# A change to a kernel

A Trainium2 kernel in Tile. Each change is traced through the code before it is run; then its result is given, and at the end why.

## The inputs

From the reference program:

~~~python
D_MODEL = 1024
BATCH = 1
SEQ = 1024
DEPTH = 1
GRID_W = 64
CTX_LEN = 256
D_BRANCH = D_MODEL // 2
NA_HEAD_DIM = 64
NA_HEADS = D_BRANCH // NA_HEAD_DIM
WIN_ROWS = 8
WIN_COLS = 16
Q_COLS = 16
BAND_COLS = min(Q_COLS + WIN_COLS, GRID_W)
SHORT_CONV_W = 3
CONF_CONV_W = 31
N_BRANCH = 3
EPS = 1e-6
NEG_INF = -1e30
A_Q = 0 * D_BRANCH
A_K = 1 * D_BRANCH
A_V = 2 * D_BRANCH
A_Z = 3 * D_BRANCH
B_B = 4 * D_BRANCH
B_C = 5 * D_BRANCH
B_V = 6 * D_BRANCH
B_Z = 7 * D_BRANCH
C_GLU = 8 * D_BRANCH
C_Z = 10 * D_BRANCH
GATES = 11 * D_BRANCH
D_IN = GATES + N_BRANCH * D_MODEL
kernel_name = 'hybrid_na_shortconv_conformer_dit'
_drawn_inputs = setup_inputs
def setup_inputs(seed: int = 0) -> dict:
    key = jax.random.key(seed)
    ks = jax.random.split(key, 20)
    def nrm(k, shape, scale):
        return jax.random.normal(k, shape, jnp.float32) * scale
    return {
        'x': nrm(ks[0], (BATCH, SEQ, D_MODEL), 1.0),
        'c': nrm(ks[1], (BATCH, D_MODEL), 1.0),
        'ctx': nrm(ks[2], (BATCH, CTX_LEN, D_MODEL), 1.0),
        'c_ctx': nrm(ks[3], (D_MODEL,), 1.0),
        'norm_g': 1.0 + nrm(ks[4], (DEPTH, D_MODEL), 0.05),
        'w_ada': nrm(ks[5], (DEPTH, D_MODEL, 3 * D_MODEL), D_MODEL ** -0.5),
        'b_ada': nrm(ks[6], (DEPTH, 3 * D_MODEL), 0.02),
        'w_in': nrm(ks[7], (DEPTH, D_MODEL, D_IN), D_MODEL ** -0.5),
        'q_norm_g': 1.0 + nrm(ks[8], (DEPTH, NA_HEAD_DIM), 0.05),
        'k_norm_g': 1.0 + nrm(ks[9], (DEPTH, NA_HEAD_DIM), 0.05),
        'rpb': nrm(ks[10], (DEPTH, NA_HEADS, 2 * WIN_ROWS - 1, 2 * WIN_COLS - 1), 0.1),
        'conv_short_w': nrm(ks[11], (DEPTH, SHORT_CONV_W, D_BRANCH), SHORT_CONV_W ** -0.5),
        'conv_conf_w': nrm(ks[12], (DEPTH, CONF_CONV_W, D_BRANCH), CONF_CONV_W ** -0.5),
        'conv_conf_b': nrm(ks[13], (DEPTH, D_BRANCH), 0.02),
        'ln_conf_g': 1.0 + nrm(ks[14], (DEPTH, D_BRANCH), 0.05),
        'ln_conf_b': nrm(ks[15], (DEPTH, D_BRANCH), 0.02),
        'w_out_a': nrm(ks[16], (DEPTH, D_BRANCH, D_MODEL), D_BRANCH ** -0.5),
        'w_out_b': nrm(ks[17], (DEPTH, D_BRANCH, D_MODEL), D_BRANCH ** -0.5),
        'w_out_c': nrm(ks[18], (DEPTH, D_BRANCH, D_MODEL), D_BRANCH ** -0.5),
        'w_o': nrm(ks[19], (DEPTH, D_MODEL, D_MODEL), D_MODEL ** -0.5),
    }
def setup_inputs(seed=0):
    import zlib
    import numpy as np
    out = dict(_drawn_inputs(seed))
    spreads = {}
    factors = {'ctx': 3.369,
     'q_norm_g': 8.0,
     'k_norm_g': 8.0,
     'rpb': 49.503,
     'conv_conf_b': 8.0,
     'ln_conf_g': 7.172,
     'ln_conf_b': 27.228}
    for name, (base, spread) in spreads.items():
        noise = np.random.default_rng([zlib.crc32(name.encode()), seed]).standard_normal(out[name].shape)
        drawn = base * np.exp(spread * noise) if base else spread * noise
        out[name] = __import__('jax').numpy.asarray(drawn.astype(out[name].dtype))
    for name, factor in factors.items():
        out[name] = (out[name] * factor).astype(out[name].dtype)
    return out
~~~

## The kernel

This version passes the check below. Parts that the changes do not touch are left out, as marked.

~~~python
from contextlib import ExitStack
import concourse.bass as bass
import concourse.tile as tile
from concourse import mybir
from concourse._compat import with_exitstack
from concourse.masks import make_identity
F32 = mybir.dt.float32
F32R = mybir.dt.float32r
BF16 = mybir.dt.bfloat16
AF = mybir.ActivationFunctionType
ALU = mybir.AluOpType
AX = mybir.AxisListType
PSUM = bass.MemoryType.PSUM
DRAM = bass.MemoryType.DRAM
P = 128
D = 1024
KT = 8
S = 1024
L = 256
EPS = 1e-6
HD = 64
IMG_W = 48
TYPE_OFF = (0, 288, 672)
MASK_N = 960
QB = 8
SPAN = 384
KINDS = ((TYPE_OFF[1], 3, 0, 0), (TYPE_OFF[0], 2, 0, SPAN), (TYPE_OFF[2] + 96, 2, 1, SPAN + 256))
FIRST_COL = (0, 8, 0)
BIAS_AT = (SPAN, 0, SPAN + 256)
SLOTS = 20
WARM = 10
NT = 2
ROWS = 15
LAG = 3
EARLY = 6
BEHIND = 4
RAW1 = 6
GATED = 6
CTX_AT = (8, 3, 3, 3)
CTX_ROWS = {5: 4, 4: 5, 3: 6, 2: 7, 1: 7, 0: 7}
@with_exitstack
def tile_hybrid(ctx: ExitStack, tc, x, xT, cx, cond, crow, ng, w_ada, b_ada, wqkv, wz,
# ... lines 43 to 45 left out
    cst = ctx.enter_context(tc.tile_pool(name="cst", bufs=1))
    hp_pool = ctx.enter_context(tc.tile_pool(name="hT", bufs=1, reuse_waits="tile"))
    edge = ctx.enter_context(tc.tile_pool(name="edge", bufs=1, side="right"))
    edge.tile([P, 32], F32, name="edge")
    rp = ctx.enter_context(tc.tile_pool(name="rp", bufs=6, side="right"))
    wctx = ExitStack()
    wp = wctx.enter_context(tc.tile_pool(name="w", bufs=9, side="right"))
    dram = ctx.enter_context(tc.tile_pool(name="dram", bufs=1, space=DRAM))
    mctx = ExitStack()
    ps_m = mctx.enter_context(tc.tile_pool(name="ps_m", bufs=2, space=PSUM))
    ps_q = mctx.enter_context(tc.tile_pool(name="ps_q", bufs=1, space=PSUM))
    small = cst.tile([P, 56], F32, name="pad0")
    ident = cst.tile([P, P], F32, name="ident")
    make_identity(nc, ident)
    half_neg = cst.tile([P, 8], F32, name="half_neg")
    pool.memset(half_neg, -0.5)
    def const(src, shape, name):
        t = cst.tile(shape, F32, name=name)
        nc.sync.dma_start(t, src)
        return t
    def rsqrt_mean(dst, ss, n, k):
        pool.tensor_scalar(out=dst, in0=ss, scalar1=1.0 / n, scalar2=EPS, op0=ALU.mult, op1=ALU.add)
        state["pow"] = pool.tensor_tensor(out=dst, in0=dst, in1=half_neg[:, :k], op=ALU.pow)
    def split_chunk(src, n, lo_eng, raw=None):
        wp = state["wp"]
        if raw is None:
            raw = wp.tile([P, 384], F32, tag="wr", name="wr", bufs=3)
            nc.sync.dma_start(raw[:, :n], src)
        hi = wp.tile([P, 384], F32R, tag="wh", name="wh")
        act.copy(hi[:, :n], raw[:, :n])
        lo = wp.tile([P, 384], F32R, tag="wl", name="wl")
        lo_eng.tensor_tensor(out=lo[:, :n], in0=raw[:, :n], in1=hi[:, :n].bitcast(F32), op=ALU.subtract)
        return hi, lo
    def load_w(src, kts, lo_eng):
        parts = []
        for k0 in range(0, kts, 3):
            n = min(3, kts - k0)
            hi, lo = split_chunk(src[:, k0 * P : (k0 + n) * P], n * P, lo_eng)
            for i in range(n):
                parts.append((hi[:, i * P : (i + 1) * P], lo[:, i * P : (i + 1) * P]))
        return parts
    def mm3(ps, terms):
        n = len(terms)
        for i, (ah, al, bh, bl) in enumerate(terms):
            pe.matmul(ps, ah, bh, start=i == 0, stop=False)
            pe.matmul(ps, ah, bl, start=False, stop=False)
            pe.matmul(ps, al, bh, start=False, stop=i == n - 1)
    def qkv_weights(hp):
        return [split_chunk(wqkv[hp, :, k * 384 : (k + 1) * 384], 384, (dve, pool)[k % 2]) for k in range(KT)]
    vd = [dram.tile([S, P], F32, name=f"vd{i}") for i in range(4)]
    yad = [dram.tile([P, S], F32, name=f"yad{i}") for i in range(4)]
    ud = [dram.tile([P, S], F32, name=f"ud{i}") for i in range(4)]
    zad = [dram.tile([P, S], F32, name=f"zad{i}") for i in range(4)]
    zbd = [dram.tile([P, S], F32, name=f"zbd{i}") for i in range(4)]
    ysd = [dram.tile([P, S], F32, name=f"ysd{i}") for i in range(4)]
    zcd = [dram.tile([P, S], F32, name=f"zcd{i}") for i in range(4)]
    cvd = [dram.tile([P, S], F32, name=f"cvd{i}") for i in range(4)]
    gd = [dram.tile([P, S], F32, name=f"gd{i}") for i in range(3 * KT)]
    td = [[dram.tile([P, 512], F32, name=f"td{i}{j}") for j in range(4)] for i in range(4)]
    ZA, BG, CG, BV, BZ, CA, CGL, CZ, GT = 0, 4, 8, 12, 16, 20, 24, 28, 32
# ... lines 106 to 108 left out
    def pairs():
        g = iter(gate_no)
        two_gates = lambda: ("gate", next(g), next(g))
        for i in range(4):
            if i % 2 == 0:
                yield "bz", i, i + 1
            yield "b_start", i, None
            yield two_gates()
            yield "b_end", i, next(g)
        for i in range(4):
            yield ("cz", i, i + 1) if i % 2 == 0 else ("za", i - 1, i)
            yield two_gates()
    plan = list(pairs())
    whole_groups = (0, 10)
    ahead_of = [n for n in range(len(plan)) if n not in whole_groups]
    last_gates = gate_no[20:]
    def lead(n):
        kind, i, _ = plan[n]
        return {"bz": BZ, "b_start": CG, "gate": GT, "b_end": BG, "cz": CZ, "za": ZA}[kind] + i
    state = {"wp": wp}
    qg8 = cst.tile([P, 1], F32, name="qg8")
    kgn = cst.tile([P, 1], F32, name="kgn")
    def qkv(hp, w=None, cts=None, first=(), mid=None):
        w = w or qkv_weights(hp)
        qT = a1.tile([P, QB, P], F32, tag="qT", name="qT")
        kT = a1.tile([P, 8, P], F32, tag="kT", name="kT")
        kcT = a1.tile([P, L], F32, tag="kcT", name="kcT")
        tms = []
        def image(ts):
            for t in ts:
# ... lines 139 to 141 left out
                else:
                    ps = ps_m.tile([P, 512], F32, tag="m", name="ps")
                    mm3(ps[:, :384], [(hcols(0, k, sl), hcols(1, k, sl), w[k][0], w[k][1]) for k in range(KT)])
                tm = a1.tile([P, 256], F32, tag="tm", name="tm", bufs=5)
                raw = a1.tile([P, 384], F32, tag="raw", name="raw", bufs=3)
# ... lines 147 to 150 left out
                if t % 4 == 3:
                    hf = t // 4
                    ps = ps_q.tile([P, 512], F32, tag="q", name="psq")
# ... lines 154 to 157 left out
                    ps = ps_q.tile([P, 512], F32, tag="q", name="psk")
# ... lines 159 to 163 left out
        def values():
            vb = a1.tile([P, 8, P], F32, tag="vb", name="vb")
            vsrc = vd[hp].rearrange("(r j c) d -> j r c d", r=16, j=8, c=8)
            for j in range(8):
                state["vb"] = nc.sync.dma_start(vb[:, j, :], vsrc[j])
            return vb
        def context():
            if not state["vc"]:
                a1.tile([P, 2 * L], F32R, tag="cht", name="cht", bufs=4)
            state["vc"] = 1
            vc = [a1.tile([P, 2, P], F32R, tag=f"vc{h}", name="vc") for h in range(2)]
            pc = [ps_m.tile([P, 512], F32, tag="m", name="psc"), ps_q.tile([P, 512], F32, tag="q", name="psc")]
            for k in range(KT):
                if cts:
                    cht = cts[k // 2][:, k % 2]
                else:
                    cht = a1.tile([P, 2 * L], F32R, tag="cht", name="cht", bufs=4)
# ... lines 181 to 188 left out
            pst_ = ps_q.tile([P, 512], F32, tag="q", name="pskc")
            raws = []
            for t in range(2):
                tm = a1.tile([P, 256], F32, tag="tm", name="tmc", bufs=5)
                raw = a1.tile([P, 384], F32, tag="raw", name="rawc", bufs=3)
# ... lines 194 to 199 left out
            for t, raw in enumerate(raws):
                for h in range(2):
# ... lines 202 to 204 left out
                    act.copy(hi, src)
                    with tc.issue_after(state["kc"][0].ins):
                        pool.tensor_tensor(out=lo, in0=src, in1=hi.bitcast(F32), op=ALU.subtract)
            return vc
# ... lines 209 to 217 left out
        state[hp] = (qT, kT, kcT, vb, vc)
    def norm(ps, dst, n):
        sq = a1.tile([P, 256], F32, tag="sqh", name="sqh", bufs=1)
        state["sq"] = act.activation(sq[:, : n * HD], ps, AF.Square)
        ss = cst.tile([P, 4], F32, tag="ssh", name="ssh", bufs=3)
        state["red"] = dve.tensor_reduce(out=ss[:, :n], in_=sq[:, : n * HD].rearrange("p (h d) -> p h d", d=HD), axis=AX.X, op=ALU.add)
        rsqrt_mean(ss[:, :n], ss[:, :n], HD, n)
        dve.tensor_tensor(out=dst.rearrange("p (h d) -> p h d", d=HD), in0=ps.rearrange("p (h d) -> p h d", d=HD),
                          in1=ss[:, :n].rearrange("p (h o) -> p h o", o=1).broadcast_to([P, n, HD]), op=ALU.mult)
    hlf = [[hp_pool.tile([P, 2, 512], F32R, name=f"ha{k}") for k in range(KT)]]
    def hcols(part, k, sl):
        o = sl.start // 512
        return hlf[o][k][:, part, sl.start - o * 512 : sl.stop - o * 512]
    chd = dram.tile([KT, P, 2 * L], F32, name="chd")
    def tmp(name="tmp"):
        return rp.tile([P, 512], F32, tag="tmp", name=name)
    mkd = dram.tile([2, P, MASK_N], F32, name="mkd")
    rpd = dram.tile([8, HD, 16, IMG_W], F32, name="rpd")
    def eight_columns():
        nc.sync.dma_start(mkd.rearrange("w (h c) n -> h w (c n)", c=8), mask.rearrange("h (r w c) n -> (h r) w (c n)", w=2, c=8))
        nc.sync.dma_start(rpd.rearrange("a (r c) k m -> (a r) (c k m)", c=8),
                          rpbs.rearrange("a (r w c) k m -> w (a r) (c k m)", w=2, c=8)[0])
    a1ctx = ExitStack()
    a1 = a1ctx.enter_context(tc.tile_pool(name="a1", bufs=1))
    A_t = cst.tile([P, KT, 2], F32, name="A_t")
    state["vc"] = 0
    B_t = cst.tile([P, KT, 2], F32, name="B_t")
    def glu(i):
        for _ in glu_steps(i, lambda src: load_w(src, KT, pool), lambda name: ps_m.tile([P, 512], F32, tag="m", name=name)):
            pass
# ... lines 248 to 263 left out
    with tc.tile_pool(name="st", bufs=1) as st, tc.tile_pool(name="ps_t", bufs=1, space=PSUM) as pst:
        zr = rp.tile([P, 512], F32R, tag="tmp", name="zr")
        dve.tensor_copy(zr, half_neg[:, 0:1].broadcast_to([P, 512]))
        warm = pst.tile([P, 512], F32, tag="t", name="warm", bufs=NT)
        for i in range(WARM):
            pe.matmul(warm, zr[:, :P], zr, start=True, stop=True)
        def row4k(name, dt=F32):
            return st.tile([P, D], dt, tag="row", name=name, bufs=ROWS)
        def four(t):
            return t.rearrange("p (a b n) -> p a b n", a=2, b=2)
        def two(t):
            return t.rearrange("p (a n) -> p a n", a=2)
        cond_t = const(cond, [P, KT, 2], "cond_t")
        cst.tile([P, KT, 2], F32, name="sig")
        act.activation(cond_t, cond_t, AF.Silu)
        def silu_rows(i):
            r = st.tile([P, D], F32, name=("sc", "sc1")[i])
            for h in range(2):
                ps = pst.tile([P, 512], F32, tag="t", name="c_ps", bufs=NT)
                for k in range(4):
                    pe.transpose(out=ps[:, k * P : k * P + P], in_=cond_t[:, 4 * h + k, i : i + 1].broadcast_to([P, P]), identity=ident)
                if i:
                    act.copy(r[:, B512[h]], ps)
                else:
                    dve.tensor_copy(r[:, B512[h]], ps)
            return four(r)
        def load_w_ada(k):
            ws = []
            for j in (1, 0):
                w = four(hp_pool.tile([P, D], F32, tag=f"hb{7 - 2 * k - j}", name="wada") if 2 * k + j < EARLY else row4k("wada"))
                nc.sync.dma_start(w, four(w_ada[j, k]))
                ws.append(w)
            return ws
        def load_x(src, t, x_):
            nc.sync.dma_start(x_, four(src[t * P : (t + 1) * P, :]))
            return x_
        def normed(xt, eng=dve):
            sq = st.tile([P, 2, 2, 256], BF16, tag="sq", name="sq")
            n = state["x"] = state.get("x", -1) + 1
            ss, rs = small[:, n : n + 1], small[:, 10 + n : 11 + n]
            act.activation(sq, xt, AF.Square, accum_out=ss)
            rsqrt_mean(rs, ss, D, 1)
            if eng is act:
                act.activation(xt, xt, AF.Identity, scale=rs)
            else:
                eng.tensor_scalar(out=xt, in0=xt, scalar1=rs, scalar2=None, op0=ALU.mult)
            return xt
        def modulated(k, tiles, i, hi, lo, on=act, sub=dve):
            n = len(tiles) * P
            pt = pst.tile([P, 512], F32, tag="t", name="xT_ps", bufs=NT)
            for j, xt in enumerate(tiles):
                pe.transpose(out=pt[:, j * P : (j + 1) * P], in_=xt[:, k // 4, k % 4 // 2, k % 2 * P : k % 2 * P + P], identity=ident)
            a, b = A_t[:, k, i : i + 1], B_t[:, k, i : i + 1]
            act.activation(hi, pt[:, :n], AF.Identity, bias=b, scale=a)
            xh = st.tile([P, 512], F32, tag="xh", name="xh", bufs=3)
            if on is act:
                act.activation(xh[:, :n], pt[:, :n], AF.Identity, bias=b, scale=a)
            else:
                dve.tensor_scalar(out=xh[:, :n], in0=pt[:, :n], scalar1=a, scalar2=b, op0=ALU.mult, op1=ALU.add)
            sub.tensor_tensor(out=lo, in0=xh[:, :n], in1=hi.bitcast(F32), op=ALU.subtract)
        sc = silu_rows(0)
        ng_t = const(ng, [P, KT], "ng_t")
        b_t = const(b_ada, [P, 24], "b_t")
        b1 = cst.tile([P, KT], F32, name="b1")
        pool.tensor_scalar(out=b1, in0=b_t[:, 8:16], scalar1=1.0, scalar2=None, op0=ALU.add)
        x0 = [load_x(x, t, four(a1.tile([P, D], F32, tag=("qT", "kT", "vb")[t], name="xt")) if t < 3 else four(row4k("xt"))) for t in range(4)]
        wa = [load_w_ada(0)]
        scx = silu_rows(1)
        first = [ps_m.tile([P, 512], F32, tag="m", name="ps") for t in range(2)]
        first += [pst.tile([P, 512], F32, tag="k", name="ps", bufs=3) for t in range(3)]
        first.append(ps_q.tile([P, 512], F32, tag="q", name="ps"))
        dx = small[:, 36:52].rearrange("p (k j) -> p k j", j=2)
        w0 = []
        def image_ada(k):
            junk = st.tile([P, 2, 2, 256], BF16, tag="junk", name="junk", bufs=1)
            da = small[:, 20 + 2 * k : 22 + 2 * k]
            for j in range(2):
                dve.scalar_tensor_tensor(out=junk, in0=wa[k][j], scalar=1.0, in1=sc, op0=ALU.mult, op1=ALU.mult,
                                         accum_out=da[:, j : j + 1])
            dve.tensor_scalar(out=A_t[:, k, 0:1], in0=da[:, 0:1], scalar1=b1[:, k : k + 1], scalar2=ng_t[:, k : k + 1], op0=ALU.add, op1=ALU.mult)
            state["ada"] = dve.tensor_scalar(out=B_t[:, k, 0:1], in0=da[:, 1:2], scalar1=b_t[:, k : k + 1], scalar2=None, op0=ALU.add)
        def ctx_ada(i):
            k, j = i // 2, i % 2
            junk = st.tile([P, 2, 2, 256], BF16, tag="junk", name="junk", bufs=1)
            dve.scalar_tensor_tensor(out=junk, in0=wa[k][j], scalar=1.0, in1=scx, op0=ALU.mult, op1=ALU.mult, accum_out=dx[:, k, j : j + 1])
        image_ada(0)
        for xt in x0:
            normed(xt)
        x1 = []
        def outer(k, ts):
            for t in ts:
                o, sl = first[t][:, :384], slice(t * P, t * P + P)
                pe.matmul(o, hcols(0, k, sl), w0[k][0], start=k == 0, stop=False)
                pe.matmul(o, hcols(0, k, sl), w0[k][1], start=False, stop=False)
                pe.matmul(o, hcols(1, k, sl), w0[k][0], start=False, stop=k == KT - 1)
        gated = []
        def load_rows(src, quarters=None):
            if quarters:
                hi, lo = ([t[:, i] for t in quarters[2 * n : 2 * n + 2] for i in range(2)] for n in range(2))
            else:
                hi, lo = ([t[:, o : o + 256] for o in range(0, D, 256)] for t in (row4k("ghi", F32R), row4k("glo", F32R)))
            for o in range(4):
                raw = wp.tile([P, 384], F32, tag="wr", name="wr", bufs=3)
                state["rows"] = nc.sync.dma_start(raw[:, :256], src[:, o * 256 : o * 256 + 256])
                act.copy(hi[o], raw[:, :256])
                dve.tensor_tensor(out=lo[o], in0=raw[:, :256], in1=hi[o].bitcast(F32), op=ALU.subtract)
            return [(hi[k // 2][:, k % 2 * P : k % 2 * P + P], lo[k // 2][:, k % 2 * P : k % 2 * P + P]) for k in range(KT)]
        hlf.append([])
        def second(k):
            hlf[1].append(hp_pool.tile([P, 2, 512], F32R, tag=f"hb{k}", name=f"hb{k}"))
            modulated(k, x1, 0, hcols(0, k, slice(512, 768)), hcols(1, k, slice(512, 768)))
            outer(k, (4, 5))
        for k in range(KT):
            raw = tmp("wraw")[:, :384]
            nc.sync.dma_start(raw, wqkv[0, :, k * 384 : k * 384 + 384])
            if k:
                wa.append(load_w_ada(k))
                image_ada(k)
            w0.append([wp.tile([P, 384], F32R, tag=t, name=t) for t in ("wh", "wl")])
            act.copy(w0[k][0], raw)
            with tc.issue_after(state["ada"].ins):
                dve.tensor_tensor(out=w0[k][1], in0=raw, in1=w0[k][0].bitcast(F32), op=ALU.subtract)
            modulated(k, x0, 0, hcols(0, k, B512[0]), hcols(1, k, B512[0]))
            outer(k, range(4))
            with tc.issue_after(state["ada"].ins):
                for i in CTX_ROWS:
                    if CTX_ROWS[i] == k:
                        ctx_ada(i)
            if k == 1:
                x1 += [normed(load_x(x, t, four(row4k("xt"))), act) for t in (4, 5)]
            if k >= LAG:
                second(k - LAG)
            if k == GATED:
                gated.append(load_rows(wz[CGL], [a1.tile([P, 2, 256], F32R, tag="cht", name="grow", bufs=4) for _ in range(4)]))
            if k == KT - 1:
                x2 = [normed(load_x(x, t, four(row4k("xt"))), act) for t in (6, 7)]
        for k in range(KT - LAG, KT):
            second(k)
        late = [i ^ 1 for i in range(2 * KT) if i ^ 1 not in CTX_ROWS]
# ... lines 403 to 406 left out
        def rest_image():
            for k in range(KT):
                modulated(k, x2, 0, hcols(0, k, slice(768, S)), hcols(1, k, slice(768, S)), (act, dve)[k % 2])
                with tc.issue_after(state["ada"].ins):
                    for i in late[: 1 + k % 2]:
                        ctx_ada(late.pop(0))
        rest_image()
        xc = [normed(load_x(cx, t, four(row4k("xt"))), (dve, act)[t]) for t in range(2)]
        pool.tensor_tensor(out=A_t[:, :, 1], in0=dx[:, :, 0], in1=b1, op=ALU.add)
        pool.tensor_tensor(out=A_t[:, :, 1], in0=A_t[:, :, 1], in1=ng_t, op=ALU.mult)
        pool.tensor_tensor(out=B_t[:, :, 1], in0=dx[:, :, 1], in1=b_t[:, :8], op=ALU.add)
        ch0 = []
        def context_h():
            for k in range(0, KT, 2):
                c = two(row4k("ch0", F32R))
                for i in range(2):
                    modulated(k + i, xc, 1, c[:, i, :L], c[:, i, L:], dve, pool)
                state["chd"] = nc.sync.dma_start(chd[k : k + 2].rearrange("k p n -> p k n"), c.bitcast(F32))
                ch0.append(c)
        def middle():
            g = glu_steps(0, lambda src: gated.pop() if gated else load_rows(src), lambda name: pst.tile([P, 512], F32, tag="k", name=name, bufs=3))
            for c in (0, 1, 0):
                context_h() if c else next(g, None)
            with tc.issue_after(state["rows"].ins):
                eight_columns()
        w1raw = []
        for k in range(0, RAW1, 2):
            r = row4k("w1raw")
            nc.sync.dma_start(r[:, :768], wqkv[1, :, k * 384 : k * 384 + 768])
            w1raw += [r[:, :384], r[:, 384:768]]
# ... lines 437 to 439 left out
    with tc.tile_pool(name="at", bufs=1, reuse_waits="tile") as at, \
            tc.tile_pool(name="ps_s", bufs=1, space=PSUM) as ps_s, \
            tc.tile_pool(name="ps_p", bufs=2, space=PSUM) as ps_p:
        mk = at.tile([P, 768], BF16, name="mk")
        o = 0
        for src, j, w, _ in KINDS:
# ... lines 446 to 450 left out
        for h in range(2):
            t = at.tile([P, SPAN + 512], F32, name=f"bias{h}")
            with tc.issue_after(state["kc"][0].ins):
                pool.memset(t, 1e30)
            biases.append(t)
        qlz = []
        for h in range(2):
            t = at.tile([P, QB, P], F32R, name=f"qlz{h}")
            with tc.issue_after(state["kc"][0].ins):
                pool.memset(t[HD - h * HD : P - h * HD].bitcast(F32), 0.0)
            qlz.append(t)
        phl = [at.tile([P, SLOTS, P], F32R, name=n) for n in ("phi", "plo")]
        def stacks(hp, h):
# ... lines 464 to 466 left out
            qd = at.tile([P, QB, P], F32R, tag=f"qd{h}", name="qd")
            ql = qlz[h]
            ks = at.tile([P, 8, P], F32R, tag=f"ks{h}", name="ks")
            kc = at.tile([P, L], F32R, tag=f"kc{h}", name="kc")
            vs = at.tile([P, 8, P], F32R, tag=f"vs{h}", name="vs")
# ... lines 472 to 481 left out
        def bias_of(head):
            t = biases[head % 2]
            for r0 in (0, 6):
                img = at.tile([P, 320], F32, tag="img", name="img", bufs=2)[:, : 6 * IMG_W].rearrange("p (r m) -> p r m", m=IMG_W)
# ... lines 486 to 497 left out
        def near(b):
            return max(0, b - 1), min(QB, b + 2)
        def scores(b0, qd, ql, ks, kc, bias):
            sc = ps_s.tile([P, 2, L], F32, tag="sc", name="sc")
            mn = cst.tile([P, 8], F32, tag="mn", name="mn", bufs=4)
            pts = []
            for i in range(2):
                pe.matmul(sc[:, i], qd[:, b0 + i], kc, start=True, stop=False)
                pe.matmul(sc[:, i], ql[:, b0 + i], kc, start=False, stop=True)
            dve.tensor_reduce(out=mn[:, 0:2], in_=sc, axis=AX.X, op=ALU.min)
            for i in range(2):
                b = b0 + i
# ... lines 510 to 512 left out
                sl = ps_s.tile([P, 512], F32, tag="sl", name="sl")
                pe.matmul(sl[:, :n], qd[:, b], ks[:, j0:j1], start=True, stop=False)
                pe.matmul(sl[:, :n], ql[:, b], ks[:, j0:j1], start=False, stop=True)
                pt = at.tile([P, SPAN + L], F32, tag="pt", name="pt", bufs=4)
                pl, pc = pt[:, SPAN - n : SPAN], pt[:, SPAN:]
                dve.tensor_tensor_reduce(pl, sl[:, :n], bias[:, o : o + n], 1.0, mn[:, i : i + 1], ALU.add, ALU.min, mn[:, 2 + i : 3 + i])
                e = act.activation(pc, sc[:, i], AF.Exp, bias=mn[:, 2 + i : 3 + i], scale=-1.0, accum_out=mn[:, 4 + 2 * i : 5 + 2 * i])
                act.activation(pl, pl, AF.Exp, bias=mn[:, 2 + i : 3 + i], scale=-1.0, accum_out=mn[:, 5 + 2 * i : 6 + 2 * i])
                pts.append((pt, n))
            state.setdefault("exp", e)
# ... lines 523 to 527 left out
        def turned(srcs, hi, lo, dims):
            pp = ps_p.tile([P, 512], F32, tag="pp", name="pp")
            for c, src in enumerate(srcs):
                pe.transpose(out=pp[:, c * P : c * P + P], in_=src, identity=ident)
            v = pp[:, : len(srcs) * P].rearrange("p (c n) -> p c n", c=dims)
            act.copy(hi, v)
            dve.tensor_tensor(out=lo, in0=v, in1=hi.bitcast(F32), op=ALU.subtract)
        def attend(hp):
            ya = at.tile([P, 16, 64], F32, tag="ya", name="ya", bufs=1)
            for h in range(2):
                bias = bias_of(2 * hp + h)
                with tc.issue_after(state["exp"].ins) if hp == 0 and h else ExitStack():
                    qd, ql, ks, kc, vs, vc = stacks(hp, h)
                hs = slice(h * HD, h * HD + HD)
                os = slice(HD - h * HD, P - h * HD)
                for half in range(2):
                    q0, k0 = 4 * half, 3 * half
                    py = ps_s.tile([P, 512], F32, tag="py", name="py")
                    sent = []
                    def weigh(w, s0, s1, o, last=False):
                        for part in phl:
                            state["py"] = pe.matmul(py[:, o * P : (o + s1 - s0) * P], w, part[:, s0:s1].rearrange("p s n -> p (s n)"),
                                                    start=not sent, stop=last and part is phl[1], skip_group_check=True)
                            sent.append(1)
                    def keys(j):
                        a, b = max(q0, j - 1), min(q0 + 4, j + 2)
                        s0 = 2 * (j - k0) + a - q0
                        weigh(vs[:, j], s0, s0 + b - a, a - q0)
# ... lines 556 to 578 left out
        def quarter_bank():
            state["qb"] = state.get("qb", 0) + 1
            if state["qb"] % 3 == 0:
                return ps_q.tile([P, 512], F32, tag="q", name="qps")
            return ps_m.tile([P, 512], F32, tag="m", name="qps")
        def quarter_part(part, n, w, ps):
# ... lines 585 to 592 left out
            if part == 0:
                p1d[n] = dst = dram.tile([P, 512], F32, name=f"p1d{n}")
# ... lines 595 to 598 left out
            else:
                c11d[n] = dst = dram.tile([P, 512], F32, name=f"c11d{n}")
                act.copy(t, ps)
            nc.sync.dma_start(dst, t)
        def first_quarters(ns):
            begun = None
            for n in (*ns, None):
                new = None
                if n is not None:
                    new = n, load_w(wz[lead(n)], KT, pool), quarter_bank()
                    quarter_part(0, *new)
                if begun:
                    quarter_part(1, *begun)
                begun = new
        def h_sums(j):
            def whole(o, k):
                t = tmp("hsum")
                pool.tensor_tensor(out=t, in0=hlf[o][k][:, 0].bitcast(F32), in1=hlf[o][k][:, 1].bitcast(F32), op=ALU.add)
                return t
            def less(i, a, b):
                pool.tensor_tensor(out=b, in0=a, in1=b, op=ALU.subtract)
                nc.sync.dma_start(td[i][j], b)
# ... lines 621 to 626 left out
            less(3, b21, t1)
        with tc.issue_after(state["kc"][0].ins), tc.issue_after(state["kc"][1].ins), tc.issue_after(state["kc"][2].ins):
            attend(0)
        for hp in range(4):
# ... lines 631 to 650 left out
    tp = ctx.enter_context(tc.tile_pool(name="tp", bufs=1, reuse_waits="tile"))
    sctx = ExitStack()
    sp = sctx.enter_context(tc.tile_pool(name="sp", bufs=1, reuse_waits="tile"))
# ... lines 654 to 657 left out
    def s512(name, tag="s", bufs=5, dt=F32):
        return sp.tile([P, 512], dt, tag=tag, name=name, bufs=bufs)
    def split(hi, lo, src, eng):
        act.copy(hi, src)
        eng.tensor_tensor(out=lo, in0=src, in1=hi.bitcast(F32), op=ALU.subtract)
    def sub(eng, dst, a, b):
        eng.tensor_tensor(out=dst, in0=a, in1=b, op=ALU.subtract)
    def pair(t):
        return t[:, 0], t[:, 1]
# ... lines 667 to 669 left out
    T = [[pair(tp.tile([P, 2, 512], F32R, tag=f"T{i}", name=f"T{i}", bufs=4)) for j in range(4)] for i in (1, 2, 3)]
    T4 = [pair(hlf[1][j]) for j in range(4)]
    def load_t(blocks, i):
        for j in range(4):
            hi, lo = blocks[j]
            nc.sync.dma_start(lo.bitcast(F32), td[i][j])
            split(hi, lo, lo.bitcast(F32), dve)
# ... lines 677 to 679 left out
    for ct in (BZ, BZ + 1):
        r = sp.tile([P, S], F32, tag="y", name="wry", bufs=2)
# ... lines 682 to 687 left out
    for src in (early[0], early_s[1]):
        ahead.append([s512(n, "hs", 4, F32R) for n in ("ah", "al")])
        split(*ahead[-1], src, dve)
    with tc.issue_after(state["py"].ins):
        first_quarters(ahead_of[-BEHIND:])
    mctx.close()
    wctx.close()
    gctx = ExitStack()
    wq = ctx.enter_context(tc.tile_pool(name="wq", bufs=1, side="right", reuse_waits="tile"))
    pctx = gctx
    ps_g = gctx.enter_context(tc.tile_pool(name="ps_g", bufs=5, space=PSUM, reuse_waits="tile"))
    ps_h = gctx.enter_context(tc.tile_pool(name="ps_h", bufs=1, space=PSUM, reuse_waits="tile"))
    ps_c = gctx.enter_context(tc.tile_pool(name="ps_c", bufs=1, space=PSUM, reuse_waits="tile"))
    def desk(name):
        return ps_h.tile([P, 512], F32, tag="h", name=name)
    def bank(name):
        return ps_g.tile([P, 512], F32, tag="g", name=name)
    def conv_steps():
        for i in range(4):
            u = sp.tile([P, 1056], F32, tag="upad", name="upad", bufs=2)
# ... lines 708 to 710 left out
            acc = ps_c.tile([P, S], F32, tag="cv", name="cv")
# ... lines 712 to 723 left out
    def conv_step(n):
        for _ in range(n):
            next(conv, None)
    def wsplit(src, eng):
        hi = wq.tile([P, 512], F32R, tag="wh", name="wh", bufs=8)
        lo = wq.tile([P, 512], F32R, tag="wl", name="wl", bufs=8)
        split(hi, lo, src, eng)
        return hi, lo
    def product(ps, w, blocks, first, last):
        for j in range(4):
            ks = slice(j * P, j * P + P)
            wh, wl = w[0][:, ks], w[1][:, ks]
            bh, bl = blocks[j]
            pe.matmul(ps, wh, bh, start=first and j == 0, stop=False, skip_group_check=True)
            pe.matmul(ps, wh, bl, start=False, stop=False, skip_group_check=True)
            pe.matmul(ps, wl, bh, start=False, stop=last and j == 3, skip_group_check=True)
    def add(ps, t, name):
        o = tmp(name)
        dve.tensor_tensor(out=o, in0=ps, in1=t, op=ALU.add)
        return o
    def ev(name):
        return sp.tile([P, 512], F32, tag="ev", name=name, bufs=4)
    def raw_rows():
        state["wr"] = state.get("wr", 0) + 1
        if state["wr"] % 4 == 0:
            return sp.tile([P, D], F32, tag="wrs", name="wrs")
        return wq.tile([P, D], F32, tag="wr", name="wr", bufs=3)
    def group(ct0, ct1, use0, use1, raw=None, sums=None, wa=None, wf=None, n=None):
        p1 = s512("p1", "hs", 4)
        if not raw:
            raw = []
            if n is not None:
                nc.sync.dma_start(p1, p1d[n])
            for ct in (ct0, ct1):
# ... lines 758 to 768 left out
        if n is None:
            a = bank("ga")
            product(a, wa or wsplit(a11, pool), B11, True, True)
            act.copy(p1, a)
        else:
# ... lines 774 to 808 left out
    def of(kind, name, dt=F32R):
        tag = homes[kind][turn[kind] % len(homes[kind])]
        turn[kind] += 1
        if tag[0] == "T":
            return tp.tile([P, S], dt, tag=tag, name=name, bufs=4)
        return hp_pool.tile([P, S], dt, tag=tag, name=name)
    def loaded_y(i, name):
        hi, lo = of("yb", name), of("yb", name)
        nc.sync.dma_start(lo.bitcast(F32), ysd[i])
        for b in range(2):
            split(hi[:, B512[b]], lo[:, B512[b]], lo[:, B512[b]].bitcast(F32), dve)
        return hi, lo
    def a_load(i):
        hi, lo = (of(("ya1", "ya0")[i // 2], "ya") for _ in range(2))
        nc.sync.dma_start(hi.bitcast(F32), yad[i])
        nc.sync.dma_start(lo.bitcast(F32), zad[i])
        return hi, lo
    def a_result(hi, lo):
        for b in range(2):
            sl = B512[b]
            t = tmp("yz")
            pool.tensor_tensor(out=t, in0=hi[:, sl].bitcast(F32), in1=lo[:, sl].bitcast(F32), op=ALU.mult)
            split(hi[:, sl], lo[:, sl], t, pool)
            yield
    yb_s, cv, wnext = [], [], {}
    def w_raw(br, dm):
        r = wq.tile([P, D], F32, tag="wr", name="wro", bufs=3)
        for n in range(2):
            nc.sync.dma_start(r[:, B512[n]], wout[br, dm + n])
        for n in range(2):
            wnext[br, dm + n] = r[:, B512[n]]
    def cut(w):
        return [(w[0][:, k * P : k * P + P], w[1][:, k * P : k * P + P]) for k in range(w[0].shape[-1] // P)]
    def w_merge(br, dm):
        if (br, dm) not in wnext:
            w_raw(br, dm)
        w = wnext[br, dm]
        if not isinstance(w, list):
            w = cut(wsplit(w, dve if dm % 2 else pool))
            wnext[br, dm] = w
        return w
    def last_two(cts, uses):
        raw, sums = [], []
        for n, (ct0, ct1) in enumerate(cts):
            r = []
            for ct in (ct0, ct1):
                t = sp.tile([P, S], F32, tag="y", name="wry", bufs=2) if n else wq.tile([P, D], F32, tag="wr", name="wr", bufs=3)
# ... lines 856 to 859 left out
        def s_(n, a, b, op, name):
            t = s512(name)
            pool.tensor_tensor(out=t, in0=a, in1=b, op=op)
            return t
# ... lines 864 to 909 left out
    def run(*args, **kw):
        g = group(*args, **kw)
        next(g)
        if open_:
            next(open_.pop(), None)
        next(g)
        open_.append(g)
    def gate_out(i):
        def use(b, t):
            o = tmp("gate") if b == 0 else t
            act.activation(o, t, AF.Tanh, scale=0.5)
            nc.sync.dma_start(gd[i][:, B512[b]], o)
        return use
    def silu_out(dst):
        def use(b, t):
            o = tmp("silu")
            act.activation(o, t, AF.Silu)
            nc.sync.dma_start(dst[:, B512[b]], o)
        return use
    def b_start(n, i):
        u = sp.tile([P, 1026], F32, tag="bu", name="bu", bufs=1)
# ... lines 931 to 933 left out
        def meet(b, t):
            if b == 0 and b not in held and n not in c11d:
                c = tmp("c11")
                act.copy(c, t)
                t = c
            if b in held:
                pool.tensor_tensor(out=u[:, 1 + b * 512 : 513 + b * 512], in0=held[b], in1=t, op=ALU.mult)
            held[b] = t
        run(CG + i, BV + i, meet, meet, n=ahead_n(n))
        return u
    def ahead_n(n):
        return n if n in p1d else None
    def b_end(n, i, g, u):
        y = sp.tile([P, S], F32, tag="y", name="by", bufs=2)
        act.activation(y, u[:, 0:S], AF.Identity, scale=cs_t[:, i, 0:1])
        for j in (1, 2):
            dve.scalar_tensor_tensor(out=y, in0=u[:, j : j + S], scalar=cs_t[:, i, j : j + 1], in1=y, op0=ALU.mult, op1=ALU.add)
        def last(b, t):
            z = ev("zb")
            nc.sync.dma_start(z, zbd[i][:, B512[b]])
            (pool if b or n in c11d else dve).tensor_tensor(out=z, in0=t, in1=z, op=ALU.mult)
            pool.tensor_tensor(out=z, in0=z, in1=y[:, B512[b]], op=ALU.mult)
            nc.sync.dma_start(ysd[i][:, B512[b]], z)
        run(BG + i, GT + g, last, gate_out(g), n=ahead_n(n))
    for n, (kind, i, j) in enumerate(plan):
# ... lines 959 to 965 left out
        else:
            ct, dst = {"bz": (BZ, zbd), "za": (ZA, zad), "cz": (CZ, zcd)}[kind]
            if n == 0:
                kw.update(raw=early, sums=early_s, wa=ahead[0], wf=ahead[1])
            run(ct + i, ct + j, silu_out(dst[i]), silu_out(dst[j]), **kw)
    next(open_.pop(), None)
    conv_step(200)
    rest = last_gates
# ... lines 974 to 977 left out
    bp = ctx.enter_context(tc.tile_pool(name="bp", bufs=1, reuse_waits="tile"))
    ps_x = ctx.enter_context(tc.tile_pool(name="ps_x", bufs=6, space=PSUM, reuse_waits="tile"))
    ps_l = ctx.enter_context(tc.tile_pool(name="ps_l", bufs=2, space=PSUM, reuse_waits="tile"))
    def big(name, n=S, dt=F32):
        return bp.tile([P, n], dt, tag="big", name=name, bufs=8)
    lng_t = const(lng, [P, 4], "lng_t")
    lnb_t = const(lnb, [P, 4], "lnb_t")
    ones = bp.tile([P, P], F32, name="ones")
    onesr = bp.tile([P, P], F32R, name="onesr")
    pool.memset(ones, 1.0)
    act.copy(onesr, ones)
    def loaded(src, name, t=None):
        t = big(name) if t is None else t
        nc.sync.dma_start(t, src)
        return t
    mt = [None] * KT
    M11, M21, M22, MT1, MT2, MT3, MT4, t4 = ([None] * 4 for _ in range(8))
    def halves(t):
        return t[:, :512], t[:, 512:]
    def part(blocks, j, kind, src):
        blocks[j] = halves(of(kind, "mb"))
        split(*blocks[j], src, dve)
    def merge(br, ys, beside=lambda dm, b: None):
        for dm in range(KT):
# ... lines 1002 to 1005 left out
            for b in range(2):
                sl = B512[b]
                ps = ps_x.tile([P, 512], F32, tag="x", name="ops") if dm or br != 1 else ps_l.tile([P, 512], F32, tag="l", name="ops")
# ... lines 1009 to 1018 left out
    def blocks(dm, b, ps):
# ... lines 1020 to 1033 left out
        else:
            M22[j] = halves(hp_pool.tile([P, S], F32R, tag=f"ha{dm}", name="mb"))
# ... lines 1036 to 1043 left out
    gate = cst.tile([P, KT], F32, name="gate")
    def ltmp(name):
        return bp.tile([P, 512], F32, tag="ltmp", name=name, bufs=2)
    def col_sums(src_fn, res):
        for b in range(2):
            ps = ps_l.tile([P, 512], F32, tag="l", name="sums")
            ready = []
            def total(i, hi, lo):
                pe.matmul(ps, onesr, hi, start=i == 0, stop=False)
                pe.matmul(ps, onesr, lo, start=False, stop=i == 3)
            for i in range(4):
                s = src_fn(i, b)
                hi = bp.tile([P, 512], F32R, tag="lnh", name="lnh", bufs=3)
                lo = bp.tile([P, 512], F32R, tag="lnl", name="lnl", bufs=3)
                split(hi, lo, s, dve)
                ready.append((i, hi, lo))
                if i:
                    total(*ready.pop(0))
                yield
            total(*ready.pop(0))
            res.append(ps)
    def square(i, b):
        t = ltmp("sq")
        act.activation(t, cv[i][:, B512[b]], AF.Square)
        return t
    def norm_steps():
# ... lines 1070 to 1077 left out
        var = cst.tile([P, KT], F32, name="var")
        for b in range(2):
            for t in range(4):
                j = ltmp("junk")
                dve.tensor_tensor_reduce(j[:, :P], sums[b][:, t * P : (t + 1) * P], ident, 1.0, 0.0, ALU.mult, ALU.add,
                                         var[:, b * 4 + t : b * 4 + t + 1])
# ... lines 1084 to 1098 left out
        for b in range(2):
            ps = ps_l.tile([P, 512], F32, tag="l", name="rstd")
# ... lines 1101 to 1115 left out
    def gate_steps():
        cr = big("cr")
        nc.sync.dma_start(cr, crow[0:1, :].broadcast_to([P, D]))
        crs = big("crs")
        act.activation(crs, cr, AF.Silu)
        for k in range(KT):
            gw = big("gw")
            nc.sync.dma_start(gw, w_ada[2, k])
            yield
            dve.tensor_tensor_reduce(gw, gw, crs, 1.0, 0.0, ALU.mult, ALU.add, gate[:, k : k + 1])
        dve.tensor_tensor(out=gate, in0=gate, in1=b_t[:, 16:24], op=ALU.add)
        dve.tensor_scalar(out=gate, in0=gate, scalar1=0.5, scalar2=None, op0=ALU.mult)
# ... lines 1128 to 1130 left out
    def a_steps():
        for i in range(4):
            yield from a_result(*a_parts[i])
            ya_s.append(a_parts[i])
    asteps = a_steps()
    def beside_b(dm, b):
        if dm < 2:
            a_parts.append(a_load(2 * dm + b))
        else:
            next(asteps, None)
        for _ in range(3 if dm > 1 else 0):
            next(steps, None)
        if dm > 2 or dm + b == 3:
            next(gsteps, None)
    def beside_a(dm, b):
        for _ in range(2):
            next(steps, None)
# ... lines 1148 to 1154 left out
    def m_splits(j):
        with tc.issue_after(state["fin"].ins):
            t2, t3 = halves(mt[j])
            for blk, src in ((MT2, t2), (MT3, t3), (MT4, t4[j])):
                blk[j] = halves(hp_pool.tile([P, S], F32R, tag=f"ha{j}", name="mb") if blk is MT4 else of("yb", "mb"))
                ps = ps_l.tile([P, 512], F32, tag="l", name="copy")
                act.copy(ps, src)
                split(*blk[j], ps, dve)
    def fin_bank(name):
        return ps_x.tile([P, 512], F32, tag="x", name=name)
    def w_sum(name, a, b, op):
        state["ws"] = state.get("ws", 0) + 1
        t = bp.tile([P, 512], F32, tag=("lnh", "lnl")[state["ws"] % 2], name=name, bufs=3)
        pool.tensor_tensor(out=t, in0=a, in1=b, op=op)
        return t
    def w_rows(n):
        out_ = []
        for i in range(2):
            r = wq.tile([P, D], F32, tag="wr", name="wrf", bufs=3)
            nc.sync.dma_start(r, wo[2 * n + i])
            out_ += halves(r)
        return out_
    def put(dm, b, ps, base):
        o = tmp("o")
        dve.scalar_tensor_tensor(out=o, in0=ps, scalar=gate[:, dm : dm + 1], in1=base, op0=ALU.mult, op1=ALU.add)
        nc.sync.dma_start(out[dm, :, B512[b]], o)
# ... lines 1181 to 1206 left out
        def corner():
            e = fin_bank("fe")
            product(e, wsplit(s4, dve), M22, True, True)
            return e
# ... lines 1211 to 1256 left out
def arrays(i):
# ... lines 1258 to 1260 left out
    w_in, w_ada = a["w_in"][0], a["w_ada"][0]
    x = a["x"][0]
    rp = np.pad(a["rpb"][0], ((0, 0), (4, 5), (8, 9)))
    sh, sr, sc = rp.strides
    rp = np.lib.stride_tricks.as_strided(rp[:, 7:, 15:], (8, 8, 16, 16, IMG_W), (sh, -sr, -sc, sr, sc))
    return {
# ... lines 1267 to 1279 left out
        "qg": c(np.tile(a["q_norm_g"][0], 2).reshape(P, 1)),
        "kg": c(np.tile(a["k_norm_g"][0], 2).reshape(P, 1)),
# ... lines 1282 to 1289 left out
def build(ins):
    import concourse.bacc as bacc
    nc = bacc.Bacc("TRN2", target_bir_lowering=False, num_devices=1, dynamic_dma_scratch_size=1024)
    aps = {n: nc.dram_tensor(f"in_{n}", v.shape, F32, kind="ExternalInput").ap() for n, v in ins.items()}
    out = nc.dram_tensor("out_0", (KT, P, S), F32, kind="ExternalOutput").ap()
    with tile.TileContext(nc, schedule_with_timeline_sim=True) as tc:
        tile_hybrid(tc, **aps, out=out)
    return nc
def kernel(**inputs):
    from concourse.bass_utils import run_bass_kernel_spmd
    import numpy as np
    ins = arrays(inputs)
    nc = build(ins)
    r = run_bass_kernel_spmd(nc, [{f"in_{n}": v for n, v in ins.items()}], core_ids=[0])
    return np.ascontiguousarray(r.results[0]["out_0"].reshape(D, S).T).reshape(1, S, D)
~~~

## The check

Each version is built for the chip and then run in the instruction-level simulator with its race detector on. The run must end, and the outputs must be finite and agree with the reference within bounds. A version can fail by a data race, a semaphore race, a deadlock, NaN or inf, wrong values, a read of memory that it has not written, or a refusal by the build. The simulator fills memory that was never written with NaN and refuses most reads of bytes that still belong to an earlier tile. Tile gives a tile its slot at its first write; tiles of one tag take their slots in the order in which the code first writes them, while other ready work may be reordered; a deadlock over slots is found when the kernel is built.

## Change 1, to the kernel above

~~~diff
--- before.py
+++ after.py
@@ -35,9 +35,8 @@
 EARLY = 6
 BEHIND = 4
 RAW1 = 6
-GATED = 6
+GATED = 7
 CTX_AT = (8, 3, 3, 3)
-CTX_ROWS = {5: 4, 4: 5, 3: 6, 2: 7, 1: 7, 0: 7}
 @with_exitstack
 def tile_hybrid(ctx: ExitStack, tc, x, xT, cx, cond, crow, ng, w_ada, b_ada, wqkv, wz,
                 wout, wo, qg, kg, rpbs, mask, cs, cf, cfb, lng, lnb, out):
@@ -313,7 +312,7 @@
             pt = pst.tile([P, 512], F32, tag="t", name="xT_ps", bufs=NT)
             for j, xt in enumerate(tiles):
                 pe.transpose(out=pt[:, j * P : (j + 1) * P], in_=xt[:, k // 4, k % 4 // 2, k % 2 * P : k % 2 * P + P], identity=ident)
-            a, b = A_t[:, k, i : i + 1], B_t[:, k, i : i + 1]
+            a, b = (A_t[:, k, 1:2], B_t[:, k, 1:2]) if i else (AB[:, k, 0:1], AB[:, k, 1:2])
             act.activation(hi, pt[:, :n], AF.Identity, bias=b, scale=a)
             xh = st.tile([P, 512], F32, tag="xh", name="xh", bufs=3)
             if on is act:
@@ -326,6 +325,11 @@
         b_t = const(b_ada, [P, 24], "b_t")
         b1 = cst.tile([P, KT], F32, name="b1")
         pool.tensor_scalar(out=b1, in0=b_t[:, 8:16], scalar1=1.0, scalar2=None, op0=ALU.add)
+        ab = cst.tile([P, 2, KT, 2], F32, name="ab")
+        pool.memset(ab[:, 1], 1.0)
+        for src, t in ((b1, ab[:, 0, :, 0:1]), (b_t[:, :8], ab[:, 0, :, 1:2]), (ng_t, ab[:, 1, :, 0:1])):
+            pool.tensor_copy(t, src.rearrange("p (k o) -> p k o", o=1))
+        AB = cst.tile([P, KT, 2], F32, name="AB")
         x0 = [load_x(x, t, four(a1.tile([P, D], F32, tag=("qT", "kT", "vb")[t], name="xt")) if t < 3 else four(row4k("xt"))) for t in range(4)]
         wa = [load_w_ada(0)]
         scx = silu_rows(1)
@@ -338,14 +342,19 @@
             junk = st.tile([P, 2, 2, 256], BF16, tag="junk", name="junk", bufs=1)
             da = small[:, 20 + 2 * k : 22 + 2 * k]
             for j in range(2):
-                dve.scalar_tensor_tensor(out=junk, in0=wa[k][j], scalar=1.0, in1=sc, op0=ALU.mult, op1=ALU.mult,
-                                         accum_out=da[:, j : j + 1])
-            dve.tensor_scalar(out=A_t[:, k, 0:1], in0=da[:, 0:1], scalar1=b1[:, k : k + 1], scalar2=ng_t[:, k : k + 1], op0=ALU.add, op1=ALU.mult)
-            state["ada"] = dve.tensor_scalar(out=B_t[:, k, 0:1], in0=da[:, 1:2], scalar1=b_t[:, k : k + 1], scalar2=None, op0=ALU.add)
+                state["ada"] = dve.scalar_tensor_tensor(out=junk, in0=wa[k][j], scalar=1.0, in1=sc, op0=ALU.mult, op1=ALU.mult,
+                                                        accum_out=da[:, j : j + 1])
+            pool.tensor_tensor(out=da, in0=da, in1=ab[:, 0, k], op=ALU.add)
+            pool.tensor_tensor(out=AB[:, k], in0=da, in1=ab[:, 1, k], op=ALU.mult)
         def ctx_ada(i):
             k, j = i // 2, i % 2
+            if i < EARLY:
+                w = four(row4k("wada"))
+                nc.sync.dma_start(w, four(w_ada[1 - j, k]))
+            else:
+                w = wa[k][j]
             junk = st.tile([P, 2, 2, 256], BF16, tag="junk", name="junk", bufs=1)
-            dve.scalar_tensor_tensor(out=junk, in0=wa[k][j], scalar=1.0, in1=scx, op0=ALU.mult, op1=ALU.mult, accum_out=dx[:, k, j : j + 1])
+            dve.scalar_tensor_tensor(out=junk, in0=w, scalar=1.0, in1=scx, op0=ALU.mult, op1=ALU.mult, accum_out=dx[:, k, j : j + 1])
         image_ada(0)
         for xt in x0:
             normed(xt)
@@ -385,21 +394,17 @@
                 dve.tensor_tensor(out=w0[k][1], in0=raw, in1=w0[k][0].bitcast(F32), op=ALU.subtract)
             modulated(k, x0, 0, hcols(0, k, B512[0]), hcols(1, k, B512[0]))
             outer(k, range(4))
-            with tc.issue_after(state["ada"].ins):
-                for i in CTX_ROWS:
-                    if CTX_ROWS[i] == k:
-                        ctx_ada(i)
             if k == 1:
                 x1 += [normed(load_x(x, t, four(row4k("xt"))), act) for t in (4, 5)]
             if k >= LAG:
                 second(k - LAG)
+            if k == KT - 1:
+                x2 = [normed(load_x(x, t, four(row4k("xt"))), act) for t in (6, 7)]
             if k == GATED:
                 gated.append(load_rows(wz[CGL], [a1.tile([P, 2, 256], F32R, tag="cht", name="grow", bufs=4) for _ in range(4)]))
-            if k == KT - 1:
-                x2 = [normed(load_x(x, t, four(row4k("xt"))), act) for t in (6, 7)]
         for k in range(KT - LAG, KT):
             second(k)
-        late = [i ^ 1 for i in range(2 * KT) if i ^ 1 not in CTX_ROWS]
+        late = [*range(EARLY, 2 * KT), *range(EARLY)]
         qg_t = const(qg, [P, 1], "qg_t")
         kg_t = const(kg, [P, 1], "kg_t")
         dve.tensor_scalar(out=qg8, in0=qg_t, scalar1=HD ** -0.5, scalar2=None, op0=ALU.mult)
@@ -407,10 +412,10 @@
         def rest_image():
             for k in range(KT):
                 modulated(k, x2, 0, hcols(0, k, slice(768, S)), hcols(1, k, slice(768, S)), (act, dve)[k % 2])
-                with tc.issue_after(state["ada"].ins):
-                    for i in late[: 1 + k % 2]:
-                        ctx_ada(late.pop(0))
         rest_image()
+        with tc.issue_after(state["ada"].ins):
+            for i in late:
+                ctx_ada(i)
         xc = [normed(load_x(cx, t, four(row4k("xt"))), (dve, act)[t]) for t in range(2)]
         pool.tensor_tensor(out=A_t[:, :, 1], in0=dx[:, :, 0], in1=b1, op=ALU.add)
         pool.tensor_tensor(out=A_t[:, :, 1], in0=A_t[:, :, 1], in1=ng_t, op=ALU.mult)
~~~

### Trace

1. The diff, hunk by hunk.
 - Constants: `GATED` goes from 6 to 7, and `CTX_ROWS` disappears.
 - `modulated`: for i=0 the scale and bias come from `AB[:, k, 0:1]` and `AB[:, k, 1:2]`; for i=1 they still come from column 1 of `A_t` and `B_t`.
 - New `cst` tiles: `ab` [P,2,8,2] (128 bytes per partition) and `AB` [P,8,2] (64 bytes), with one memset and three copies on GpSimd.
 - `image_ada`: the two VectorE finishing ops become two GpSimd `tensor_tensor` ops over [P,2]. `state["ada"]` is now the second reduction.
 - `ctx_ada`: for i < 6 the weights are loaded again into a `row` tile.
 - Main loop: the context reductions leave it, and `x2` is loaded before `gated`.
 - `late` is now 6..15 followed by 0..5, run after `rest_image()`.

2. Does the removal of `CTX_ROWS` leave a dangling name? Its printed uses were the loop over `CTX_ROWS` and the old `late`, and both are replaced. Lines 403 to 406 are left out, but the last hunk's context prints the line after `late`. No printed line still reads the name.

3. Are all bytes of `ab` written, with the right values? `pool.memset(ab[:, 1], 1.0)` fills the 16 elements of row 1. The copies then write `ab[:,0,:,0:1]` from `b1`, `ab[:,0,:,1:2]` from `b_t[:, :8]`, and `ab[:,1,:,0:1]` from `ng_t`. Each source [P,8] rearranged with o=1 is [P,8,1], which matches each destination. So `ab[:,0,k]` is (b1, b) and `ab[:,1,k]` is (ng, 1). `b1` is written by `pool.tensor_scalar(out=b1, ...)` just above; `ng_t` and `b_t` come from `const` DMAs above. The overwrite of half of row 1 after the memset is two writes to one tile, which Tile orders.

4. Is the arithmetic of `image_ada` the same? `load_w_ada` runs `for j in (1, 0)`, so `wa[k][0]` is `w_ada[1,k]` and `wa[k][1]` is `w_ada[0,k]`.
 - k=0: `da` is `small[:, 20:22]`, and the result is ((da0 + b1)·ng, (da1 + b)·1).
 - k=4: `small[:, 28:30]`. k=7: `small[:, 34:36]`, which ends where `dx` at 36 begins.
 The old code computed (da0 + b1)·ng and da1 + b. Multiplying by 1.0 changes nothing. The `normed` columns use 0..9 and 10..19 for ten tiles (4+2+2+2), so nothing overlaps.

5. Are the new ops legal and ordered? All operands are fp32 in SBUF on partitions 0 to 127, so GpSimd may take them; no PSUM is involved. The Trainium skill's GPSIMD Engine Reference says a Pool instruction may read stale bytes where a different core wrote those partitions in the preceding Pool instruction. Here each core rereads its own sixteen partitions, and Tile also adds waits for the dependency through `da`. The VectorE accumulator write to `da` precedes the Pool add across engines, and that is a tracked read-after-write.

6. Who writes `AB[:, k]` before `modulated(k, x0, 0, ...)` reads it? For k=0, `image_ada(0)` stands before the loop. For k≥1, `image_ada(k)` stands earlier in the same trip. `second(k - LAG)` and `rest_image()` read columns written earlier. `AB` is a Python name bound before the first call of `modulated`. For i=1, `A_t[:, :, 1]` and `B_t[:, :, 1]` are written by the three Pool ops after all sixteen `ctx_ada` calls. Column 0 of `A_t` and `B_t` is now unwritten; the printed readers take only `1:2`, which closes the question of NaN from there.

7. Does every `dx` element get written with the right product? `late` = 6..15, 0..5 covers sixteen values.
 - i=6: k=3, j=0, using `wa[3][0]`.
 - i=15: k=7, j=1.
 - i=0: k=0, j=0, loading `w_ada[1,0]`, the same matrix as `wa[0][0]`.
 - i=5: k=2, j=1, loading `w_ada[0,2]`, the same as `wa[2][1]`.
 The index `1 - j` matches the reversed order of `load_w_ada`. The new tile is written by its DMA before the reduction reads it.

8. Can the `row` tag, with `ROWS = 15`, block? First writes in order: `x0[3]` is 1; `x1` at k=1 takes 2 and 3. At k=0..2 the weights go to `hb` tags (2k+j is at most 5). k=3 takes 4 and 5, k=4 takes 6 and 7, k=5 takes 8 and 9, k=6 takes 10 and 11, k=7 takes 12 and 13, and `x2` takes 14 and 15. The count is exactly 15 with nothing released, so the loop needs no reuse.
 The sixteenth tile is the reload for i=0. By then `x0[3]` ends at `modulated(7, x0, ...)`, `x1` at `second(7)`, the ten weight tiles at i=6..15, and `x2` at `rest_image()`. All of these are earlier in the code and none waits on a reload. Tiles 16 to 21 each end at their own reduction, before `xc` (22, 23), `ch0`, and the later rows. This is why `late` begins at `EARLY`: the held weights are released first. No cycle appears.

9. What of the `hb` slots? `wa[0]` sits in hb6 and hb7, `wa[1]` in hb4 and hb5, `wa[2]` in hb2 and hb3. `second(2)` at k=5 first writes hb2, and its last old reader is now `image_ada(2)` at k=2. `second(7)` needs hb7, last read by `image_ada(0)`. The context reads no longer touch these tiles, since i < 6 reloads, so the removed loop takes no needed reader away.

10. Does `issue_after(state["ada"].ins)` still make sense? The recorded instruction is still on VectorE, as are the subtractions and reductions in the blocks. The edge at trip k goes to `image_ada(k)`, already traced, whose inputs are its DMA and `sc`. The reload DMAs are on another engine and get no edge. All edges point backwards.

11. Does moving `gated` to k=7 after `x2` matter? Its quarters are four `cht` tiles of `a1` and its raws three `wr` slots, each raw released by its own copy and subtraction. `middle()` pops `gated` later, after it is filled. The later `cht` users in `context` are partly left out, but they still follow in code order. `scx` has its own tag (`sc1`), so its longer life displaces no one.

12. Space: `cst` grows by 192 bytes of data; the total cannot be formed from the printed lines, and the growth is small.

13. Weighing: values, writers and shapes agree with the old code, and no slot wait points forward. The riskiest new access is the reload for i < 6 into a full `row` tag, closed by `late = [*range(EARLY, 2 * KT), *range(EARLY)]`, which frees the held rows beforehand. The forecast is that the version will pass; what remains is the small unsummed growth and the left-out lines.

Verdict before the run: it passes the check (chance of passing: 88 in 100).

### Result

The version passed the check.

## Why change 1 passed

A near version read memory that it had not written, or went out of bounds:

~~~text
RuntimeError: Attempt to read data for sbuf tensor pad0_79 (id: 6) accessed memory that's partially uninitialized
~~~

From that version to this one:

~~~diff
--- before.py
+++ after.py
@@ -38,5 +38,4 @@
 GATED = 7
 CTX_AT = (8, 3, 3, 3)
-CTX_ROWS = {}
 @with_exitstack
 def tile_hybrid(ctx: ExitStack, tc, x, xT, cx, cond, crow, ng, w_ada, b_ada, wqkv, wz,
@@ -332,6 +331,6 @@
             pool.tensor_copy(t, src.rearrange("p (k o) -> p k o", o=1))
         AB = cst.tile([P, KT, 2], F32, name="AB")
+        x0 = [load_x(x, t, four(a1.tile([P, D], F32, tag=("qT", "kT", "vb")[t], name="xt")) if t < 3 else four(row4k("xt"))) for t in range(4)]
         wa = [load_w_ada(0)]
-        x0 = [load_x(x, t, four(a1.tile([P, D], F32, tag=("qT", "kT", "vb")[t], name="xt")) if t < 3 else four(row4k("xt"))) for t in range(4)]
         scx = silu_rows(1)
         first = [ps_m.tile([P, 512], F32, tag="m", name="ps") for t in range(2)]
@@ -350,6 +349,11 @@
         def ctx_ada(i):
             k, j = i // 2, i % 2
+            if i < EARLY:
+                w = four(row4k("wada"))
+                nc.sync.dma_start(w, four(w_ada[1 - j, k]))
+            else:
+                w = wa[k][j]
             junk = st.tile([P, 2, 2, 256], BF16, tag="junk", name="junk", bufs=1)
-            dve.scalar_tensor_tensor(out=junk, in0=wa[k][j], scalar=1.0, in1=scx, op0=ALU.mult, op1=ALU.mult, accum_out=dx[:, k, j : j + 1])
+            dve.scalar_tensor_tensor(out=junk, in0=w, scalar=1.0, in1=scx, op0=ALU.mult, op1=ALU.mult, accum_out=dx[:, k, j : j + 1])
         image_ada(0)
         for xt in x0:
@@ -391,8 +395,4 @@
             modulated(k, x0, 0, hcols(0, k, B512[0]), hcols(1, k, B512[0]))
             outer(k, range(4))
-            with tc.issue_after(state["ada"].ins):
-                for i in CTX_ROWS:
-                    if CTX_ROWS[i] == k:
-                        ctx_ada(i)
             if k == 1:
                 x1 += [normed(load_x(x, t, four(row4k("xt"))), act) for t in (4, 5)]
@@ -405,5 +405,5 @@
         for k in range(KT - LAG, KT):
             second(k)
-        late = [i ^ 1 for i in range(2 * KT) if i ^ 1 not in CTX_ROWS]
+        late = [*range(EARLY, 2 * KT), *range(EARLY)]
         qg_t = const(qg, [P, 1], "qg_t")
         kg_t = const(kg, [P, 1], "kg_t")
@@ -413,8 +413,8 @@
             for k in range(KT):
                 modulated(k, x2, 0, hcols(0, k, slice(768, S)), hcols(1, k, slice(768, S)), (act, dve)[k % 2])
-                with tc.issue_after(state["ada"].ins):
-                    for i in late[: 1 + k % 2]:
-                        ctx_ada(late.pop(0))
         rest_image()
+        with tc.issue_after(state["ada"].ins):
+            for i in late:
+                ctx_ada(i)
         xc = [normed(load_x(cx, t, four(row4k("xt"))), (dve, act)[t]) for t in range(2)]
         pool.tensor_tensor(out=A_t[:, :, 1], in0=dx[:, :, 0], in1=b1, op=ALU.add)
~~~

The place that could most easily break is the coverage of `dx`, which lives in `small` (`name="pad0"`). `dx[:, :, 0]` and `dx[:, :, 1]` are read whole by the first and the third of the three Pool ops, so all sixteen `ctx_ada` calls must come first. `late = [*range(EARLY, 2 * KT), *range(EARLY)]` lists sixteen indices, and `for i in late:` runs each one.

The near version had `CTX_ROWS = {}`, so its `late` also held sixteen entries, but `rest_image` took them by `late[: 1 + k % 2]`: one for each even k and two for each odd k, 12 in all. The entries 13, 12, 15 and 14 stayed behind, so `dx` for k=6 and k=7, columns 48 to 51 of `small`, had no writer. The message names `pad0_79` as partially uninitialized; likely the reader is the Pool add of `dx[:, :, 0]` with `b1`, as the message names no instruction.

The kernel before the change has the same loop. There, `CTX_ROWS` with six entries left ten in `late`, within the 12 takes.

The deciding rule, that a version can fail by a read of memory that it has not written, comes from the check and the message. The reloads for i < 6 fit because 15 `row` tiles are written before the sixteenth, and their readers all stand earlier.

On a chip. No chip run of this version is shown, and a pass in the simulator leaves that open.

The trace in hindsight. Step 7 decided it: it counts `late` as sixteen values and shows each `dx` element written, which is the risk the near version failed on. Step 13 instead calls the `row` reload the riskiest access; step 8's count of 15 before the first reload holds. One remark in step 2 is false: the last hunk begins at `def rest_image():`, and it is the hunk before it that prints the line after `late`, with two more. The result settles in this build the space left unsummed in step 12 and the slot order of steps 8 and 9. Step 11 rests partly on the left-out lines of `context`, and step 2 on line 406, the only one of lines 403 to 406 that no hunk prints.

To carry over. When work items move from one loop to another, count the items against the number that the loop's slices take over all trips, and check that every column a later whole-tile read needs has a writer.
